# A change to a kernel

A Trainium2 kernel in Tile. Each change is traced through the code before it is run; then its result is given, and at the end why.

## The inputs

From the reference program:

~~~python
D_MODEL = 1024
BATCH = 1
SEQ = 4096
DEPTH = 1
N_META = 16
LRU_WIDTH = 1024
LRU_HEADS = 8
LRU_BLOCK = LRU_WIDTH // LRU_HEADS
CONV_WIDTH = 4
LRU_C = 8.0
RET_HEADS = 8
RET_QK_DIM = 64
RET_V_DIM = 128
RET_QK_WIDTH = RET_HEADS * RET_QK_DIM
RET_WIDTH = RET_HEADS * RET_V_DIM
CHUNK = 128
ROPE_BASE = 10000.0
MIX_WIDTH = LRU_WIDTH + RET_WIDTH
SPLIT_SIZES = (LRU_WIDTH, LRU_WIDTH, RET_QK_WIDTH, RET_QK_WIDTH, RET_WIDTH, RET_WIDTH)
IN_WIDTH = sum(SPLIT_SIZES)
EPS = 1e-6
kernel_name = 'hymba_style_rglru_retention_hybrid'
_first_inputs = setup_inputs
_narrow_inputs = setup_inputs
~~~

The reference program's inputs, by name, type and shape:

~~~text
x: float32 [1, 4096, 1024]
meta_tokens: float32 [16, 1024]
norm_gain: float32 [1, 1024]
w_in: float32 [1, 1024, 5120]
conv_w: float32 [1, 4, 1024]
conv_b: float32 [1, 1024]
w_rg: float32 [1, 8, 128, 128]
b_rg: float32 [1, 1024]
w_ig: float32 [1, 8, 128, 128]
b_ig: float32 [1, 1024]
lru_lambda: float32 [1, 1024]
ret_norm_gain: float32 [1, 1024]
w_out: float32 [1, 2048, 1024]
final_norm_gain: float32 [1024]
~~~

## The kernel

This version passes the check below.

~~~python
import math
from contextlib import ExitStack
import numpy as np
import concourse.bass as bass
import concourse.tile as tile
from concourse import mybir
from concourse._compat import with_exitstack
F32 = mybir.dt.float32
F32R = mybir.dt.float32r
AF = mybir.ActivationFunctionType
ALU = mybir.AluOpType
PSUM = bass.MemoryType.PSUM
DRAM = bass.MemoryType.DRAM
P = 128
D = 1024
KT = D // P
SEQ = 4096
NM = 16
NT = SEQ // P
HEADS = 8
QK = 64
VD = 128
EPS = 1e-6
LW = 1024
TB = 512
NBIG = 28
@with_exitstack
def hybrid_kernel(ctx: ExitStack, tc: tile.TileContext, xa, x, meta, w_in, w_out,
                  w_rg, w_ig, vecs, fgain, trig, trigm, mask, dec, ident, out):
    nc = tc.nc
    store = nc.sync
    cpool = ctx.enter_context(tc.tile_pool(name="const", bufs=1))
    big = ctx.enter_context(tc.tile_pool(name="big", bufs=NBIG))
    raws = ctx.enter_context(tc.tile_pool(name="raws", bufs=6))
    dpool = ctx.enter_context(tc.tile_pool(name="dpool", bufs=1, space=DRAM))
    psp = ctx.enter_context(tc.tile_pool(name="psp", bufs=2, space=PSUM))
    acd = ctx.enter_context(ExitStack())
    mp = acd.enter_context(tc.tile_pool(name="mp", bufs=2))
    ydram = [dpool.tile([P, 16, P], F32, name=f"ydram{n}") for n in range(NT)]
    def const(shape, name, src=None, dtype=F32):
        t = cpool.tile(shape, dtype, name=name)
        if src is not None:
            nc.sync.dma_start(out=t, in_=src)
        return t
    vec = const([P, 10, 8], "vec", vecs)
    gain = vec[:, 0, :]
    pm_half = const([P, 8], "pm_half")
    nc.vector.memset(pm_half, -0.5)
    rstd = const([P, NT + 1], "rstd")
    ssum = const([P, NT + 1], "ssum")
    state = const([P, 2, VD], "state")
    es = const([P, NT, 2], "es")
    er = const([P, NT], "er")
    carry = const([P, 4], "carry")
    hist = const([P, 4, 3], "hist")
    hb = const([P, 2, 8], "hb")
    wsc = const([P, 16], "wsc")
    c4 = const([P, 8], "c4")
    cm2 = const([P, 8], "cm2")
    def rsqrt_mean(dst, src, np_, cols, scale):
        nc.gpsimd.tensor_scalar(dst, src, scale, EPS, op0=ALU.mult, op1=ALU.add)
        nc.gpsimd.tensor_tensor(dst, dst, pm_half[:np_, :cols], op=ALU.pow)
    def channel_constants():
        nc.vector.tensor_scalar(hb, vec[:, 2:4, :], 0.5, None, op0=ALU.mult)
        nc.vector.memset(wsc[:, 0:8], 0.5)
        nc.vector.tensor_scalar(wsc[:, 8:16], vec[:, 5, :], 0.5, None, op0=ALU.mult)
        lam = vec[:, 4, :]
        tmp = {}
        for nm in ("ee", "nabs", "z", "zp", "w", "w2", "acc", "ml", "sp"):
            tmp[nm] = const([P, 8], "lam_" + nm)
        ee, nabs, z, zp, w, w2, acc, ml, sp = tmp.values()
        nc.vector.memset(ee, math.e)
        nc.scalar.activation(nabs, lam, AF.Abs)
        nc.vector.tensor_scalar(nabs, nabs, -1.0, None, op0=ALU.mult)
        nc.gpsimd.tensor_tensor(z, ee, nabs, op=ALU.pow)
        nc.vector.tensor_scalar(zp, z, 2.0, None, op0=ALU.add)
        nc.vector.reciprocal(zp, zp)
        nc.vector.tensor_tensor(w, z, zp, op=ALU.mult)
        nc.vector.tensor_tensor(w2, w, w, op=ALU.mult)
        nc.vector.memset(acc, 1.0 / 19.0)
        for n in range(17, 0, -2):
            nc.vector.tensor_tensor(acc, acc, w2, op=ALU.mult)
            nc.vector.tensor_scalar(acc, acc, 1.0 / n, None, op0=ALU.add)
        nc.vector.tensor_tensor(acc, acc, w, op=ALU.mult)
        nc.vector.tensor_scalar(ml, lam, -1.0, 0.0, op0=ALU.mult, op1=ALU.max)
        nc.vector.scalar_tensor_tensor(sp, acc, 2.0, ml, op0=ALU.mult, op1=ALU.add)
        nc.vector.tensor_scalar(c4, sp, 2.0, None, op0=ALU.mult)
        nc.vector.tensor_scalar(cm2, sp, -4.0, None, op0=ALU.mult)
    def split(src, hi, lo, scale=None):
        if scale is None:
            nc.scalar.activation(hi, src, AF.Identity)
            return nc.vector.tensor_tensor(lo, src, hi.bitcast(F32), op=ALU.subtract)
        else:
            nc.scalar.activation(hi, src, AF.Identity, scale=scale)
            nc.vector.scalar_tensor_tensor(lo, src, scale, hi.bitcast(F32),
                                           op0=ALU.mult, op1=ALU.subtract)
    def mm3(ps, a, b, start, stop):
        (ah, al), (bh, bl) = a, b
        nc.tensor.matmul(ps, ah, bh, start=start, stop=False)
        nc.tensor.matmul(ps, ah, bl, start=False, stop=False)
        nc.tensor.matmul(ps, al, bh, start=False, stop=stop)
    w_lru = w_in.rearrange("(k p) c -> p k c", p=P)
    idf = None
    def lru_weight(ph, b, kind, fast):
        c0 = kind * LW + (4 * ph + b) * P
        raw = raws.tile([P, KT, P], F32, tag="raw", name="lraw")
        lloads.append(nc.sync.dma_start(out=raw, in_=w_lru[:, :, c0:c0 + P]))
        hi = big.tile([P, KT, P], F32R, tag="b", name="lwh")
        lo = big.tile([P, KT, P], F32R, tag="b", name="lwl")
        if fast:
            for k in range(KT):
                split(raw[:, k], hi[:, k], lo[:, k], scale=gain[:, k:k + 1])
        else:
            nc.gpsimd.tensor_tensor(raw, raw, gain.unsqueeze(2).to_broadcast([P, KT, P]), op=ALU.mult)
            split(raw, hi, lo)
        return hi, lo
    def gate_weight(ph):
        raw = raws.tile([P, 2, 4, P], F32, tag="raw", name="graw")
        nc.sync.dma_start(out=raw[:, 0], in_=w_rg[4 * ph:4 * ph + 4].rearrange("h i j -> i h j"))
        nc.sync.dma_start(out=raw[:, 1], in_=w_ig[4 * ph:4 * ph + 4].rearrange("h i j -> i h j"))
        hi = big.tile([P, 2, 4, P], F32R, tag="b", name="gwh")
        lo = big.tile([P, 2, 4, P], F32R, tag="b", name="gwl")
        split(raw, hi, lo)
        return hi, lo
    rws, rxs = {}, {}
    xloads = []
    lloads = []
    def ret_w(ph, kind, k2):
        if (ph, kind, k2) not in rws:
            raw = raws.tile([P, 2, 512], F32, tag="raw", name="cwraw")
            if kind == 0:
                for s in range(2):
                    c0 = 2048 + 512 * s + 256 * ph
                    nc.sync.dma_start(out=raw[:, :, s * 256:(s + 1) * 256],
                                      in_=w_lru[:, 2 * k2:2 * k2 + 2, c0:c0 + 256])
            else:
                c0 = 2048 + 1024 * kind + 512 * ph
                nc.sync.dma_start(out=raw, in_=w_lru[:, 2 * k2:2 * k2 + 2, c0:c0 + 512])
            hi = big.tile([P, 2, 512], F32R, tag="b", name="cwh")
            lo = big.tile([P, 2, 512], F32R, tag="b", name="cwl")
            for k in range(2):
                split(raw[:, k], hi[:, k], lo[:, k], scale=gain[:, 2 * k2 + k:2 * k2 + k + 1])
            rws[ph, kind, k2] = (hi, lo)
        return rws[ph, kind, k2]
    def ret_x(ph, n):
        if (ph, n) not in rxs:
            if n < 0:
                raw = raws.tile([P, KT, NM], F32, tag="raw", name="mraw")
                nc.sync.dma_start(out=raw, in_=xa[:, :, 0:NM])
                xm = big.tile([P, KT, P], F32R, tag="b", name="xm")
                nc.gpsimd.memset(xm.bitcast(F32), 0.0)
                split(raw, xm[:, :, 0:NM], xm[:, :, 32:32 + NM])
                rxs[ph, n] = xm
            else:
                i = next(j for j, tt in enumerate(ttiles) if n in tt[2])
                o = (n - ttiles[i][2][0]) * P + (NM if i == 0 else 0)
                parts = []
                for s, nm in enumerate(("xhi", "xlo")):
                    t = big.tile([P, KT, P], F32R, tag="b", name=nm)
                    nc.sync.dma_start(out=t.bitcast(F32), in_=xsd[i][s][:, :, o:o + P])
                    parts.append(t)
                rxs[ph, n] = tuple(parts)
        return rxs[ph, n]
    wst = [[[dpool.tile([P, 2, 512], F32, name=f"wst{h}_{i}_{g}") for g in range(2)] for i in range(8)]
           for h in range(2)]
    hdram = [dpool.tile([P, D], F32, name=f"hdram{n}") for n in range(NT)]
    def stage_w(h, k):
        r = []
        for kk in (k, k + 4):
            t = raws.tile([P, 2, 512], F32, tag="raw", name="sraw")
            r0 = (8 * h + kk) * P
            nc.sync.dma_start(out=t, in_=w_out[r0:r0 + P, :].rearrange("p (c d) -> p c d", c=2))
            nc.scalar.activation(t, t, AF.Identity, scale=wsc[:, 8 * h + kk:8 * h + kk + 1])
            r.append(t)
        (b11, b12), (b21, b22) = [(t[:, 0], t[:, 1]) for t in r]
        def put(i, src):
            store.dma_start(out=wst[h][i][k // 2][:, k % 2, :], in_=src)
        put(1, b11)
        put(2, b21)
        put(3, b22)
        nc.vector.tensor_tensor(b11, b12, b11, op=ALU.subtract)
        put(5, b11)
        nc.vector.tensor_tensor(b12, b22, b12, op=ALU.subtract)
        put(7, b12)
        nc.vector.tensor_tensor(b22, b22, b11, op=ALU.subtract)
        put(6, b22)
        nc.vector.tensor_tensor(b21, b21, b22, op=ALU.subtract)
        put(4, b21)
    wo = {}
    xwp = osp = gb = None
    chain = []
    def load(out_, in_):
        with ExitStack() as st:
            if chain:
                st.enter_context(tc.issue_after(chain.pop().ins))
            chain.append(nc.sync.dma_start(out=out_, in_=in_))
    ORDER = ((1, 0), (6, 1), (7, 2), (5, 3), (2, 0), (4, 2), (3, 3))
    def out_w(h, i, g):
        if (h, i, g) not in wo:
            raw = raws.tile([P, 2, 512], F32, tag="raw", name="oraw")
            load(raw, wst[h][i][g])
            pool = xwp if i in (3, 4) or (i, g) == (2, 1) else big
            hi = pool.tile([P, 2, 512], F32R, tag="b", name="owh")
            lo = pool.tile([P, 2, 512], F32R, tag="b", name="owl")
            split(raw, hi, lo)
            wo[h, i, g] = (hi, lo)
        return wo[h, i, g]
    class Unit:
        def __init__(self, h, n0, n1):
            self.h, self.n, self.y, self.raw = h, (n0, n1), {}, None
        def load(self):
            self.raw = []
            for n in self.n:
                t = raws.tile([P, 2, 4, P], F32, tag="raw", name="yraw")
                load(t, ydram[n][:, 8 * self.h:8 * self.h + 8, :].rearrange("p (g k) t -> p g k t", g=2))
                self.raw.append(t)
        def operand(self, i):
            if self.raw is None:
                self.load()
            (a11, a12), (a21, a22) = [(t[:, 0], t[:, 1]) for t in self.raw]
            if i == 6:
                if osp is None:
                    self.s1 = mp.tile([P, 4, P], F32, tag="mm", name="s1", bufs=4)
                else:
                    self.s1 = osp.tile([P, 4, P], F32, name="s1")
                nc.vector.tensor_tensor(self.s1, a21, a22, op=ALU.add)
                nc.vector.tensor_tensor(a21, a11, a21, op=ALU.subtract)
                nc.vector.tensor_tensor(a11, self.s1, a11, op=ALU.subtract)
            elif i == 3:
                nc.vector.tensor_tensor(a12, a12, a11, op=ALU.subtract)
            src = {1: a11, 6: a11, 7: a21, 5: getattr(self, "s1", None), 2: a12, 4: a22, 3: a12}[i]
            t = big.tile([P, 2, 4, P], F32R, tag="b", name="yop")
            self.y[i] = t
            return split(src, t[:, 0], t[:, 1])
    def residual(u):
        u.r = []
        for n in u.n:
            t = raws.tile([P, D], F32, tag="raw", name="xres")
            load(t, hdram[n])
            u.r.append(t)
    def late_unit(u):
        return u.h == 1 and u.n[1] == NT - 1
    def product(u, i, b):
        if i == 1:
            u.g = [psp.tile([P, 512], F32, tag=t, name=f"o{t}") for t in "abcd"]
        if i == 7:
            u.x = [osp.tile([P, D], F32, name=f"h{j}") for j in range(2)]
            if late_unit(u):
                residual(u)
        yt, ps = u.y[i], u.g[b]
        more = i in (2, 3, 4)
        for k in range(4):
            hi, lo = out_w(u.h, i, k // 2)
            ah, al = yt[:, 0, k, :], yt[:, 1, k, :]
            bh, bl = hi[:, k % 2], lo[:, k % 2]
            nc.tensor.matmul(ps, ah, bh, start=k == 0 and not more, stop=False, skip_group_check=more)
            nc.tensor.matmul(ps, ah, bl, start=False, stop=False, skip_group_check=more)
            mm = nc.tensor.matmul(ps, al, bh, start=False, stop=k == 3, skip_group_check=more)
        return mm
    def combine(u, i):
        g = u.g
        if i == 1:
            u.u = osp.tile([P, 512], F32, name="u2")
            nc.scalar.copy(out=u.u, in_=g[0])
            return
        if i == 6:
            return nc.vector.tensor_tensor(u.u, u.u, g[1], op=ALU.add)
        x0, x1 = u.x
        if i == 7:
            return nc.vector.tensor_tensor(x1[:, 512:], u.u, g[2], op=ALU.add)
        add = lambda o, p, q: nc.vector.tensor_tensor(o, p, q, op=ALU.add)
        if i == 5:
            return add(x1[:, 512:], x1[:, 512:], g[3])
        if late_unit(u):
            r0, r1 = u.r
            if i == 2:
                add(r0[:, 512:], r0[:, 512:], u.u)
                add(r1[:, :512], r1[:, :512], u.u)
                add(x1[:, 512:], r1[:, 512:], x1[:, 512:])
                return add(x0[:, :512], r0[:, :512], g[0])
            if i == 4:
                op = add(x1[:, :512], r1[:, :512], g[2])
                finished(u, 1, g[2])
            else:
                op = add(x0[:, 512:], r0[:, 512:], g[3])
                finished(u, 0, g[3])
            return op
        if i == 2:
            return nc.scalar.copy(out=x0[:, :512], in_=g[0])
        if i == 4:
            op = add(x1[:, :512], u.u, g[2])
            finished(u, 1, g[2])
        else:
            op = add(x0[:, 512:], u.u, g[3])
            finished(u, 0, g[3])
        return op
    ending = []
    def finished(u, j, sq):
        t, n = u.x[j], u.n[j]
        if u.h == 0:
            nc.gpsimd.dma_start(out=hdram[n], in_=t, accum_op=ALU.add)
            return
        if not late_unit(u):
            nc.gpsimd.dma_start(out=t, in_=hdram[n], accum_op=ALU.add)
        for c in range(2):
            nc.scalar.activation(sq, t[:, 512 * c:512 * c + 512], AF.Square, accum_out=es[:, n, c:c + 1])
        nc.gpsimd.tensor_scalar(er[:, n:n + 1], es[:, n, 0:1], es[:, n, 1:2], D * EPS,
                                op0=ALU.add, op1=ALU.add)
        nc.gpsimd.tensor_tensor(er[:, n:n + 1], er[:, n:n + 1], pm_half[:, 0:1], op=ALU.pow)
        ending.append((t, n))
    def end(keep=0):
        while len(ending) > keep:
            t, n = ending.pop(0)
            nc.vector.scalar_tensor_tensor(t, t, er[:, n:n + 1], gb, op0=ALU.mult, op1=ALU.mult)
            nc.gpsimd.dma_start(out=out[n * P:(n + 1) * P, :], in_=t)
    steps = []
    for h in range(2):
        for grp in [(0, 2)] + [(2 * v,) for v in range(2, 16)]:
            us = [Unit(h, n, n + 1) for n in grp]
            steps += [(u, i, b) for i, b in ORDER for u in us]
    def sweep():
        ready = 0
        for s, (u, i, b) in enumerate(steps):
            while ready < (8 if s < 4 else min(len(steps), max(10, s + 9))):
                v, j, _ = steps[ready]
                if j not in v.y:
                    sp = v.operand(j)
                ready += 1
            if s == 4:
                for j, _ in ORDER:
                    for g in range(2):
                        out_w(0, j, g)
            mm = product(u, i, b)
            if s == 3:
                yield mm, sp
                for v, j, _ in steps[:3]:
                    combine(v, j)
            if s >= 3:
                op = combine(u, i)
            if i == 4 or (i, u.n[0]) == (6, 4):
                with tc.issue_after(op.ins):
                    end(2 if i == 6 else 0)
            if u.h == 0 and u.n[1] == NT - 1:
                for g in range(2):
                    out_w(1, i, g)
        end()
    bounds = [0, NM + 2 * P] + [NM + 4 * P + TB * i for i in range(8)]
    ttiles = []
    for i in range(len(bounds) - 1):
        lo_, hi_ = bounds[i], bounds[i + 1]
        ttiles.append((lo_, hi_ - lo_, list(range(max(0, (lo_ - NM) // P), (hi_ - NM) // P))))
    xsd = [[dpool.tile([P, KT, tt[1]], F32, name=f"xs{i}_{s}") for s in range(2)]
           for i, tt in enumerate(ttiles)]
    rrow = [dpool.tile([1, TB], F32, name=f"rrow{i}") for i in range(len(ttiles))]
    with ExitStack() as ab:
        tp = ab.enter_context(tc.tile_pool(name="ab_t", bufs=1))
        def stats_tile(n):
            xn = raws.tile([P, D], F32, tag="raw", name="xn")
            if n < 0:
                nc.sync.dma_start(out=xn[:NM], in_=meta)
                nc.scalar.activation(xn[:NM], xn[:NM], AF.Square, accum_out=ssum[:NM, NT:NT + 1])
                rsqrt_mean(rstd[:NM, NT:NT + 1], ssum[:NM, NT:NT + 1], NM, 1, 1.0 / D)
                nc.gpsimd.tensor_copy(out=rstd[32:32 + NM, NT:NT + 1], in_=rstd[:NM, NT:NT + 1])
            else:
                nc.sync.dma_start(out=xn, in_=x[n * P:(n + 1) * P, :])
                nc.scalar.activation(xn, xn, AF.Square, accum_out=ssum[:, n:n + 1])
                rsqrt_mean(rstd[:, n:n + 1], ssum[:, n:n + 1], P, 1, 1.0 / D)
        def stats(i):
            t0, T, tiles = ttiles[i]
            if i == 0:
                stats_tile(-1)
            for n in tiles:
                stats_tile(n)
            if i > 0:
                store.dma_start(out=rrow[i][0, :T].rearrange("(n p) -> p n", p=P),
                                in_=rstd[:, tiles[0]:tiles[-1] + 1])
        def load_rb(ph, i):
            t0, T, tiles = ttiles[i]
            rb = mp.tile([P, TB], F32, tag="rb", name="rb", bufs=2)
            if ph == 0 and i == 0:
                pr = psp.tile([P, TB], F32, tag="c", name="pr")
                nc.tensor.matmul(pr[:, 0:NM], rstd[:NM, NT:NT + 1].to_broadcast([NM, P]), idf[:NM, :NM],
                                 start=True, stop=True)
                for j, n in enumerate(tiles):
                    nc.tensor.matmul(pr[:, NM + j * P:NM + (j + 1) * P],
                                     rstd[:, n:n + 1].to_broadcast([P, P]), idf, start=True, stop=True)
                nc.vector.tensor_copy(out=rb[:, :T], in_=pr[:, :T])
                store.dma_start(out=rrow[i][:, :T], in_=rb[0:1, :T])
            else:
                nc.sync.dma_start(out=rb[:, :T],
                                  in_=rrow[i][:, :T].partition_broadcast(P).rearrange("a b c -> a (b c)"))
            return rb
        def load_x(ph, i, k2):
            t0, T, tiles = ttiles[i]
            kk = slice(2 * k2, 2 * k2 + 2)
            if ph == 1 and i > 1:
                parts = []
                for s, nm in enumerate(("xhi", "xlo")):
                    t = big.tile([P, 2, TB], F32R, tag="b", name=nm)
                    nc.sync.dma_start(out=t[:, :, :T].bitcast(F32), in_=xsd[i][s][:, kk, :])
                    parts.append(t)
                return parts
            raw = raws.tile([P, 2, TB], F32, tag="raw", name="xraw")
            xloads.append(nc.sync.dma_start(out=raw[:, :, :T], in_=xa[:, 2 * k2:2 * k2 + 2, t0:t0 + T]))
            hi = big.tile([P, 2, TB], F32R, tag="b", name="xhi")
            lo = big.tile([P, 2, TB], F32R, tag="b", name="xlo")
            if ph == 0 and i == 0 and k2 >= 2:
                nc.scalar.activation(hi[:, :, :T], raw[:, :, :T], AF.Identity)
                nc.gpsimd.tensor_tensor(lo[:, :, :T], raw[:, :, :T], hi[:, :, :T].bitcast(F32), op=ALU.subtract)
            else:
                split(raw[:, :, :T], hi[:, :, :T], lo[:, :, :T])
            return hi, lo
        def keep_x(i, parts):
            with tc.issue_after(lloads[-1].ins):
                for k2, pair in enumerate(parts):
                    for s, t in enumerate(pair):
                        store.dma_start(out=xsd[i][s][:, 2 * k2:2 * k2 + 2, :], in_=t[:, :, :ttiles[i][1]].bitcast(F32))
        def proj(ps, wt, parts, T):
            whi, wlo = wt
            for k in range(KT):
                hi, lo = parts[k // 2]
                mm3(ps[:, :T], (whi[:, k, :], wlo[:, k, :]), (hi[:, k % 2, :T], lo[:, k % 2, :T]),
                    k == 0, k == KT - 1)
        def block_front(ph, i, b, px, rb, T):
            ch = 4 * ph + b
            xl = mp.tile([P, 3 + TB], F32, tag="xlb", name="xlb", bufs=2)
            if i == 0:
                nc.vector.memset(xl[:, 0:3], 0.0)
            else:
                nc.vector.tensor_copy(out=xl[:, 0:3], in_=hist[:, b, :])
            nc.vector.tensor_tensor(xl[:, 3:3 + T], px[:, :T], rb[:, :T], op=ALU.mult)
            nc.vector.tensor_copy(out=hist[:, b, :], in_=xl[:, T:T + 3])
            xc = mp.tile([P, TB], F32, tag="xc", name="xc", bufs=2)
            head = nc.scalar.activation(xc[:, :T], xl[:, 3:3 + T], AF.Identity,
                                 bias=vec[:, 1, ch:ch + 1], scale=vec[:, 9, ch:ch + 1])
            for j in range(3):
                conv = nc.vector.scalar_tensor_tensor(xc[:, :T], xl[:, j:j + T], vec[:, 6 + j, ch:ch + 1],
                                               xc[:, :T], op0=ALU.mult, op1=ALU.add)
            xch = mp.tile([P, TB], F32R, tag="xch", name="xch", bufs=2)
            xcl = mp.tile([P, TB], F32R, tag="xcl", name="xcl", bufs=2)
            split(xc[:, :T], xch[:, :T], xcl[:, :T])
            return xc, xch, xcl, conv, head
        def block_back(ph, gw, st, T):
            b, xc, xch, xcl, pg, rb = st
            ch = 4 * ph + b
            ps = []
            for g in range(2):
                pgt = psp.tile([P, TB], F32, tag="cd"[g], name="pgt")
                mm3(pgt[:, :T], (gw[0][:, g, b, :], gw[1][:, g, b, :]), (xch[:, :T], xcl[:, :T]), True, True)
                ps.append(pgt)
            sg = tp.tile([P, TB], F32, tag="sg", name="sg", bufs=5)
            tg = mp.tile([P, TB], F32, tag="tg", name="tg", bufs=1)
            nc.vector.tensor_tensor(sg[:, :T], pg[:, :T], rb[:, :T], op=ALU.mult)
            nc.scalar.activation(tg[:, :T], sg[:, :T], AF.Tanh, scale=0.5)
            nc.vector.scalar_tensor_tensor(sg[:, :T], tg[:, :T], 1.0, sg[:, :T], op0=ALU.add, op1=ALU.mult)
            a = tp.tile([P, TB], F32, tag="a", name="a", bufs=4)
            t = tp.tile([P, TB], F32, tag="t", name="t", bufs=4)
            m = tp.tile([P, TB], F32, tag="m", name="m", bufs=4)
            nc.scalar.activation(a[:, :T], ps[0][:, :T], AF.Tanh, bias=hb[:, 0, ch:ch + 1], scale=0.5)
            nc.scalar.activation(m[:, :T], ps[1][:, :T], AF.Tanh, bias=hb[:, 1, ch:ch + 1], scale=0.5)
            nc.scalar.activation(t[:, :T], a[:, :T], AF.Tanh, bias=c4[:, ch:ch + 1], scale=c4[:, ch:ch + 1])
            ex = nc.scalar.activation(a[:, :T], a[:, :T], AF.Exp, bias=cm2[:, ch:ch + 1], scale=cm2[:, ch:ch + 1])
            nc.vector.scalar_tensor_tensor(m[:, :T], m[:, :T], 1.0, xc[:, :T], op0=ALU.add, op1=ALU.mult)
            return b, a, t, m, sg, ex
        def tail_roots(backs, T):
            with tc.issue_after(backs[-1][-1].ins):
                for b, a, t, m, sg, ex in backs:
                    nc.scalar.activation(t[:, :T], t[:, :T], AF.Sqrt, scale=0.25)
        def tail(ph, i, back, T, tiles):
            b, a, t, m, sg, ex = back
            ch = 4 * ph + b
            nc.vector.scalar_tensor_tensor(t[:, :T], a[:, :T], 1.0, t[:, :T], op0=ALU.add, op1=ALU.mult)
            nc.vector.tensor_tensor(m[:, :T], m[:, :T], t[:, :T], op=ALU.mult)
            nc.vector.tensor_tensor_scan(t[:, :T], a[:, :T], m[:, :T],
                                         0.0 if i == 0 else carry[:, b:b + 1],
                                         op0=ALU.mult, op1=ALU.add)
            nc.vector.tensor_copy(out=carry[:, b:b + 1], in_=t[:, T - 1:T])
            nc.vector.tensor_tensor(sg[:, :T], sg[:, :T], t[:, :T], op=ALU.mult)
            o = NM if i == 0 else 0
            for j, n in enumerate(tiles):
                store.dma_start(out=ydram[n][:, ch, :], in_=sg[:, o + j * P:o + (j + 1) * P])
        lw, gws, xparts = {}, {}, {}
        def get_w(ph, b, kind, fast=False):
            if (ph, b, kind) not in lw:
                lw[ph, b, kind] = lru_weight(ph, b, kind, fast)
            return lw[ph, b, kind]
        def get_x(ph, i, k2):
            if (ph, i, k2) not in xparts:
                xparts[ph, i, k2] = load_x(ph, i, k2)
            return xparts[ph, i, k2]
        def get_g(ph):
            if ph not in gws:
                gws[ph] = gate_weight(ph)
            return gws[ph]
        last = len(ttiles) - 1
        prev = None
        backs, tails = [], []
        def finish(prev, conv=None):
            nonlocal backs, tails
            ph, gw, st, Tp, pi_, ptiles = prev
            backs.append(block_back(ph, gw, st, Tp))
            if len(backs) == 4:
                tail_roots(backs, Tp)
                tails = [(ph, pi_, bk, Tp, ptiles) for bk in backs]
                backs = []
            if tails and conv is not None:
                with tc.issue_after(conv.ins):
                    tail(*tails.pop(0))
        for ph in range(2):
            for i, (t0, T, tiles) in enumerate(ttiles):
                if ph == 0 and i == 0:
                    wz = big.tile([P, KT, P], F32R, tag="b", name="wz")
                    nc.vector.memset(wz[:, 0:4, :].bitcast(F32), 0.0)
                    pz = psp.tile([P, TB], F32, tag="c", name="pz")
                    for _ in range(12):
                        nc.tensor.matmul(pz, wz[:, 0, :], wz[:, 0:4, :], start=True, stop=True)
                    get_x(0, 0, 0)
                    get_w(0, 0, 0, True)
                parts = [get_x(ph, i, k2) for k2 in range(4)]
                if ph == 0 and i == 0:
                    get_w(0, 0, 1, True)
                    idf = const([P, P], "idf", ident)
                    get_w(0, 1, 0)
                    get_w(0, 1, 1)
                    stats(0)
                rb = None
                for b in range(4):
                    px = psp.tile([P, TB], F32, tag="a", name="px")
                    proj(px, get_w(ph, b, 0), parts, T)
                    pg = psp.tile([P, TB], F32, tag="b", name="pg")
                    proj(pg, get_w(ph, b, 1), parts, T)
                    if rb is None:
                        rb = load_rb(ph, i)
                        gw = get_g(ph)
                        if ph == 0 and i == 0:
                            channel_constants()
                    xc, xch, xcl, conv, head = block_front(ph, i, b, px, rb, T)
                    if prev is not None:
                        finish(prev, conv)
                    if b == (1 if i else 2) and ph == 0 and i < last:
                        with tc.issue_after(head.ins):
                            stats(i + 1)
                    if i == last:
                        if ph == 0:
                            if b == 0:
                                get_w(1, 0, 0)
                                get_w(1, 0, 1)
                            elif b == 1:
                                for k2 in range(3):
                                    get_x(1, 0, k2)
                            elif b == 2:
                                get_x(1, 0, 3)
                                get_g(1)
                        else:
                            if b == 0:
                                for k2 in range(3):
                                    ret_w(0, 0, k2)
                            elif b == 1:
                                ret_w(0, 0, 3)
                                ret_x(0, -1)
                            elif b == 2:
                                ret_x(0, 0)
                                ret_w(0, 1, 0)
                    prev = (ph, gw, (b, xc, xch, xcl, pg, rb), T, i, tiles)
                if (ph == 0) == (i > 1):
                    keep_x(i, parts)
            if ph == 0:
                get_w(1, 1, 0)
                get_w(1, 1, 1)
            else:
                for k2 in range(1, 4):
                    ret_w(0, 1, k2)
        finish(prev)
        while tails:
            tail(*tails.pop(0))
    with ExitStack() as cd:
        tp = cd.enter_context(tc.tile_pool(name="cd_t", bufs=2, reuse_waits="tile"))
        kp = cd.enter_context(tc.tile_pool(name="cd_c", bufs=2, reuse_waits="tile"))
        pads = []
        for nm in ("qbh", "qbl", "sbh", "sbl"):
            t = kp.tile([P, 2, 2, P], F32R, name=nm, bufs=1)
            nc.gpsimd.memset(t.bitcast(F32), 0.0)
            pads.append(t)
        qbh, qbl, sbh, sbl = pads
        def transpose4(dst, src):
            sv = src.rearrange("p (a g e) -> p a g e", a=4, g=4)
            for g in range(4):
                for q in range(4):
                    ins = nc.vector.transpose(dst[32 * g:32 * g + 32, :, 32 * q:32 * q + 32],
                                              sv[32 * q:32 * q + 32, :, g, :])
            return ins
        def state_parts():
            for j in range(2):
                r = slice(64 * j, 64 * j + 64)
                nc.scalar.copy(out=sbh[r, :, j, :], in_=state[r])
                nc.vector.tensor_tensor(sbl[r, :, j, :], state[r], sbh[r, :, j, :].bitcast(F32), op=ALU.subtract)
        late = []
        for ph in range(2):
            wts = {}
            def weights(kind):
                return [ret_w(ph, kind, k2) for k2 in range(4)]
            def proj(kind, xs):
                wt = weights(kind)
                ps = psp.tile([P, 512], F32, tag="abb"[kind], name=f"ps{kind}")
                xh, xl = xs
                for k in range(KT):
                    hi, lo = wt[k // 2]
                    mm3(ps, (xh[:, k, :], xl[:, k, :]), (hi[:, k % 2], lo[:, k % 2]), k == 0, k == KT - 1)
                return ps
            def proj_meta(kind, xm, c0):
                wt = weights(kind)
                ps = psp.tile([P, 512], F32, tag="ab"[kind], name=f"psm{kind}")
                for k in range(KT):
                    for s in range(2):
                        nc.tensor.matmul(ps[:, c0:], xm[:, k, :], wt[k // 2][s][:, k % 2, c0:],
                                         start=(k == 0 and s == 0), stop=(k == KT - 1 and s == 1))
                rm, rm32 = rstd[:NM, NT:NT + 1], rstd[32:32 + NM, NT:NT + 1]
                t = mp.tile([NM, 512], F32, tag="mm", name="mt", bufs=4)
                nc.scalar.activation(t[:, c0:], ps[32:32 + NM, c0:], AF.Identity, scale=rm32)
                r = mp.tile([NM, 512], F32, tag="mm", name="mr", bufs=4)
                nc.vector.scalar_tensor_tensor(r[:, c0:], ps[:NM, c0:], rm, t[:, c0:], op0=ALU.mult, op1=ALU.add)
                return r
            def rope(src, tg, rows, h0, h1, col, dcols):
                nh = h1 - h0
                pv = src[:rows, h0 * QK:h1 * QK].rearrange("p (h d) -> p h d", d=QK)
                m1 = mp.tile([P, 8, QK], F32, tag="tg", name="m1", bufs=1)
                m2 = mp.tile([P, 8, QK], F32, tag="xc", name="m2")
                rd = mp.tile([P, 8, QK], F32, tag="rb", name="rd")
                if col is None:
                    sc = dcols
                else:
                    sc = mp.tile([P, 8], F32, tag="sc", name="sc")
                    nc.gpsimd.tensor_scalar(sc, dcols, rstd[:, col:col + 1], None, op0=ALU.mult)
                nc.vector.tensor_tensor(m1[:rows, h0:h1], pv, tg[:rows, 0:64].unsqueeze(1).to_broadcast([rows, nh, QK]),
                                        op=ALU.mult)
                for s in range(2):
                    nc.vector.tensor_tensor(
                        m2[:rows, h0:h1, 32 * s:32 * s + 32], pv[:, :, 32 - 32 * s:64 - 32 * s],
                        tg[:rows, 64 + 32 * s:96 + 32 * s].unsqueeze(1).to_broadcast([rows, nh, 32]), op=ALU.mult)
                nc.vector.tensor_tensor(m1[:rows, h0:h1], m1[:rows, h0:h1], m2[:rows, h0:h1], op=ALU.add)
                nc.vector.tensor_tensor(rd[:rows, h0:h1], m1[:rows, h0:h1],
                                        sc.unsqueeze(2).to_broadcast([rows, nh, QK]), op=ALU.mult)
                return rd
            def front_qk(n):
                cur = {"n": n, "xs": ret_x(ph, n)}
                tg = mp.tile([P, 128], F32, tag="trig", name="tg")
                with tc.issue_after(xloads[-1].ins):
                    tl = nc.sync.dma_start(out=tg, in_=trig[n])
                with tc.issue_after(tl.ins):
                    if ph == 0:
                        store.dma_start(out=hdram[n], in_=x[n * P:(n + 1) * P, :])
                    elif n % 3 == 2 and n < 24:
                        stage_w(n // 12, n // 3 % 4)
                pqk = proj(0, cur["xs"])
                rd = rope(pqk, tg, P, 0, 8, n, dc[:, 0, :])
                kn = tp.tile([P, 2, 256], F32R, tag="kn", name="kn")
                split(rd[:, 4:8].rearrange("p h d -> p (h d)"), kn[:, 0], kn[:, 1])
                cur["rd"], cur["kn"] = rd, kn
                return cur
            def front_v(cur):
                n = cur["n"]
                pv_ = proj(1, cur["xs"])
                v = mp.tile([P, 512], F32, tag="xc", name="v")
                nc.scalar.activation(v, pv_, AF.Identity, scale=rstd[:, n:n + 1])
                cur["v"] = v
                if n < NT - 1:
                    vh = mp.tile([P, 512], F32R, tag="xch", name="vh")
                    vl = mp.tile([P, 512], F32R, tag="xcl", name="vl")
                    split(v, vh, vl)
                    cur["vs"] = (vh, vl)
            def front_g(cur):
                n = cur["n"]
                pg = proj(2, cur["xs"])
                gs = tp.tile([P, 512], F32, tag="gs", name="gs")
                th = tp.tile([P, 512], F32, tag="th", name="th", bufs=1)
                hr = tp.tile([P, 1], F32, tag="hr", name="hr")
                nc.gpsimd.tensor_scalar(hr, rstd[:, n:n + 1], 0.5, None, op0=ALU.mult)
                nc.scalar.activation(th, pg, AF.Tanh, scale=hr)
                nc.scalar.activation(gs, pg, AF.Identity, scale=rstd[:, n:n + 1])
                nc.vector.scalar_tensor_tensor(gs, th, 1.0, gs, op0=ALU.add, op1=ALU.mult)
                cur["gs"] = gs
                pT = tp.tile([P, 4, P], F32, tag="pT", name="pT", bufs=1)
                cur["tr"] = transpose4(pT, cur["rd"].rearrange("p h d -> p (h d)"))
                qh = tp.tile([P, 4, P], F32R, tag="qh", name="qh")
                ql = tp.tile([P, 4, P], F32R, tag="ql", name="ql")
                split(pT, qh, ql)
                for j in range(2):
                    r = slice(64 * j, 64 * j + 64)
                    nc.scalar.copy(out=qbh[r, :, j, :], in_=pT[r, 0:2, :])
                    nc.scalar.copy(out=qbl[r, :, j, :], in_=ql[r, 0:2, :].bitcast(F32))
                cur["q"] = (qh, ql)
            def back_s(st):
                qh, ql = st["q"]
                pS = psp.tile([P, 4, P], F32, tag="c", name="pS")
                for p2 in range(2):
                    mm3(pS[:, 2 * p2:2 * p2 + 2, :], (qh[:, 2 + p2, :], ql[:, 2 + p2, :]),
                        (qbh[:, p2], qbl[:, p2]), True, True)
                sm = tp.tile([P, 4, P], F32, tag="sm", name="sm")
                nc.vector.tensor_tensor(sm, pS, msk.rearrange("p (h c) -> p h c", c=P), op=ALU.mult)
                st["sm"] = sm
            def back_o(st):
                n, sm, v, kn = st["n"], st["sm"], st["v"], st["kn"]
                qh, ql = st["q"]
                po = psp.tile([P, 4, VD], F32, tag="d", name="po")
                for p2 in range(2):
                    mm3(po[:, 2 * p2:2 * p2 + 2, :], (qh[:, p2, :], ql[:, p2, :]), (sbh[:, p2], sbl[:, p2]),
                        True, False)
                    for j in range(2):
                        h = 2 * p2 + j
                        nc.tensor.matmul(po[:, h, :], sm[:, h, :], v[:, h * VD:(h + 1) * VD],
                                         start=False, stop=(j == 1))
                if n < NT - 1:
                    vh, vl = st["vs"]
                    pkv = psp.tile([P, 2, 2, VD], F32, tag="d", name="pkv")
                    for p2 in range(2):
                        c = slice(p2 * 128, p2 * 128 + 128)
                        c2 = slice(p2 * 256, p2 * 256 + 256)
                        mm3(pkv[:, p2], (kn[:, 0, c], kn[:, 1, c]), (vh[:, c2], vl[:, c2]), True, True)
                    for p2 in range(2):
                        for j in range(2):
                            r = slice(64 * j, 64 * j + 64)
                            nc.vector.scalar_tensor_tensor(state[r, p2, :], state[r, p2, :], dc[r, 2, p2:p2 + 1],
                                                           pkv[r, p2, j, :], op0=ALU.mult, op1=ALU.add)
                    state_parts()
                mv = tp.tile([P, 4, 2], F32, tag="mv", name="mv")
                bs = tp.tile([P, 4, 6], F32, tag="bs", name="bs")
                for h in range(4):
                    nc.vector.bn_stats(bs[:, h, :], po[:, h, :])
                    nc.vector.bn_aggr(mv[:, h, :], bs[:, h, :])
                rs = tp.tile([P, 4], F32, tag="rs", name="rs")
                rsqrt_mean(rs, mv[:, :, 1], P, 4, 1.0)
                nb = tp.tile([P, 4], F32, tag="nb", name="nb")
                nc.gpsimd.tensor_tensor(nb, mv[:, :, 0], rs, op=ALU.mult)
                nc.gpsimd.tensor_scalar(nb, nb, -1.0, None, op0=ALU.mult)
                on = mp.tile([P, 4, VD], F32, tag="xlb", name="on")
                for h in range(4):
                    nc.scalar.activation(on[:, h, :], po[:, h, :], AF.Identity, bias=nb[:, h:h + 1],
                                         scale=rs[:, h:h + 1])
                st["on"] = on
            def back_g(st):
                on = st["on"]
                nc.vector.tensor_tensor(on, on, st["gs"].rearrange("p (h d) -> p h d", d=VD), op=ALU.mult)
            def back_y(st, ph=ph):
                n, on = st["n"], st["on"]
                yt = mp.tile([P, 4, P], F32, tag="mm", name="yt", bufs=4)
                py = psp.tile([P, 4, P], F32, tag="c", name="py")
                for h in range(4):
                    nc.tensor.transpose(py[:, h, :], on[:, h, :], idf)
                nc.scalar.copy(out=yt, in_=py)
                store.dma_start(out=ydram[n][:, 8 + 4 * ph:12 + 4 * ph, :], in_=yt)
            msk = kp.tile([P, 4 * P], F32, tag="msk", name="msk", bufs=1)
            dc = mp.tile([P, 3, 8], F32, tag="dc", name="dc")
            tgm = mp.tile([P, 128], F32, tag="trig", name="tgm")
            weights(0)
            xm = ret_x(ph, -1)
            with tc.issue_after(xloads[-1].ins):
                nc.sync.dma_start(out=tgm[:NM], in_=trigm)
                nc.sync.dma_start(out=dc, in_=dec[ph])
                nc.sync.dma_start(out=msk, in_=mask[ph])
            mk = proj_meta(0, xm, 256)
            cur = front_qk(0)
            rdm = rope(mk, tgm, NM, 4, 8, None, dc[:NM, 1, 4:8])
            mv_ = proj_meta(1, xm, 0)
            vm = mv_
            front_v(cur)
            pkv = psp.tile([P, 2, 2, VD], F32, tag="d", name="pkvm")
            for h in range(4):
                p2, j = divmod(h, 2)
                nc.tensor.matmul(pkv[64 * j:64 * j + 64, p2, j, :], rdm[:NM, 4 + h, :], vm[:, h * VD:(h + 1) * VD],
                                 start=True, stop=True)
            for j in range(2):
                r = slice(64 * j, 64 * j + 64)
                nc.scalar.copy(out=state[r], in_=pkv[r, :, j, :])
            state_parts()
            front_g(cur)
            with tc.issue_after(cur["tr"].ins):
                for st, bg, by in late:
                    bg(st)
                    by(st)
            prev, prev2 = cur, None
            for n in range(1, NT + 1):
                cur = front_qk(n) if n < NT else None
                if n == NT - 1:
                    if ph == 0:
                        for k2 in range(4):
                            ret_w(1, 0, k2)
                    else:
                        for g in range(2):
                            out_w(0, 1, g)
                back_s(prev)
                if cur is not None:
                    front_v(cur)
                if n == NT - 1:
                    if ph == 0:
                        ret_x(1, -1)
                        for k2 in range(4):
                            ret_w(1, 1, k2)
                    else:
                        for g in range(2):
                            out_w(0, 6, g)
                if cur is not None:
                    front_g(cur)
                if n == NT - 1:
                    if ph == 0:
                        ret_x(1, 0)
                    else:
                        for g in range(2):
                            out_w(0, 7, g)
                back_o(prev)
                if ph == 0 and n == NT:
                    late = [(prev2, back_g, back_y), (prev, back_g, back_y)]
                elif prev2 is not None:
                    with tc.issue_after((cur or prev)["tr"].ins):
                        back_g(prev2)
                        back_y(prev2)
                prev, prev2 = cur, prev
            if ph == 1:
                sw = sweep()
                mark, sp = next(sw)
                with tc.issue_after(sp.ins):
                    back_g(prev2)
                with tc.issue_after(mark.ins):
                    back_y(prev2)
    acd.close()
    with ExitStack() as ee_:
        xwp = ee_.enter_context(tc.tile_pool(name="e_w", bufs=10, reuse_waits="tile"))
        osp = ee_.enter_context(tc.tile_pool(name="e_s", bufs=2, reuse_waits="tile"))
        gb = osp.tile([P, D], F32, name="gb", bufs=1)
        nc.sync.dma_start(out=gb, in_=fgain.partition_broadcast(P).rearrange("a b c -> a (b c)"))
        nc.vector.tensor_scalar(gb, gb, math.sqrt(D), None, op0=ALU.mult)
        for _ in sw:
            pass
def _tables():
    f = np.float32
    half = QK // 2
    inv = (10000.0 ** (-np.arange(half, dtype=np.float64) / half)).astype(f)
    ang = (np.arange(NM + SEQ, dtype=f)[:, None] * inv[None, :]).astype(f).astype(np.float64)
    cos, sin = np.cos(ang), np.sin(ang)
    tab = np.concatenate([cos, cos, -sin, sin], axis=1).astype(f)
    trigm = tab[:NM]
    trig = tab[NM:].reshape(NT, P, 128)
    lg = np.log1p(-np.exp2(-5.0 - np.arange(HEADS, dtype=np.float64)))
    idx = np.arange(P, dtype=np.float64)
    mask = np.zeros((2, P, 4, P))
    dec = np.zeros((2, P, 3, 8))
    for h in range(HEADS):
        ph, j = divmod(h, 4)
        ok = idx[None, :] >= idx[:, None]
        mask[ph, :, j, :] = np.where(ok, np.exp(-P * lg[h]), 0.0)
        dec[ph, :, 0, j] = np.exp((idx + 1.0) * lg[h])
        dec[ph, :, 0, 4 + j] = np.exp((P - 1.0 - idx) * lg[h]) * QK ** -0.5
        dec[ph, :NM, 1, 4 + j] = np.exp((NM - 1.0 - idx[:NM]) * lg[h]) * QK ** -0.5
    for ph in range(2):
        for p2 in range(2):
            for j in range(2):
                dec[ph, 64 * j:64 * j + 64, 2, p2] = np.exp(P * lg[4 * ph + 2 * p2 + j])
    return trig, trigm, mask.reshape(2, P, 4 * P).astype(f), dec.astype(f)
def kernel(**inputs):
    import concourse.bacc as _bacc
    from concourse.bass_utils import run_bass_kernel_spmd as _run
    i = {k: np.asarray(v) for k, v in inputs.items()}
    x = i["x"][0]
    col = lambda v: v.reshape(8, P).T
    trig, trigm, mask, dec = _tables()
    vecs = np.stack([col(i["norm_gain"][0]), col(i["conv_b"][0]), col(i["b_rg"][0]), col(i["b_ig"][0]),
                     col(i["lru_lambda"][0]), col(i["ret_norm_gain"][0])]
                    + [col(i["conv_w"][0, j]) for j in range(4)], axis=1)
    arrays = {
        "xa": np.concatenate([i["meta_tokens"], x]).reshape(NM + SEQ, KT, P).transpose(2, 1, 0),
        "x": x,
        "meta": i["meta_tokens"],
        "w_in": i["w_in"][0],
        "w_out": i["w_out"][0],
        "w_rg": i["w_rg"][0],
        "w_ig": i["w_ig"][0],
        "vecs": vecs,
        "fgain": i["final_norm_gain"].reshape(1, D),
        "trig": trig,
        "trigm": trigm,
        "mask": mask,
        "dec": dec,
        "ident": np.eye(P, dtype=np.float32),
    }
    nc = _bacc.Bacc("TRN2", target_bir_lowering=False, num_devices=1)
    feed, args = {}, []
    for name, a in arrays.items():
        a = np.ascontiguousarray(a)
        feed[f"in_{name}_dram"] = a
        args.append(nc.dram_tensor(f"in_{name}_dram", a.shape, mybir.dt.from_np(a.dtype),
                                   kind="ExternalInput").ap())
    args.append(nc.dram_tensor("out_0_dram", (SEQ, D), F32, kind="ExternalOutput").ap())
    with tile.TileContext(nc, schedule_with_timeline_sim=True) as tc:
        hybrid_kernel(tc, *args)
    r = _run(nc, [feed], core_ids=[0])
    return r.results[0]["out_0_dram"].reshape(1, SEQ, D)
~~~

## The check

Each version is built for the chip and then run in the instruction-level simulator with its race detector on. The run must end, and the outputs must be finite and agree with the reference within bounds. A version can fail by a data race, a semaphore race, a deadlock, NaN or inf, wrong values, a read of memory that it has not written, or a refusal by the build. The simulator fills memory that was never written with NaN and refuses most reads of bytes that still belong to an earlier tile. Tile gives a tile its slot at its first write; tiles of one tag take their slots in the order in which the code first writes them, while other ready work may be reordered; a deadlock over slots is found when the kernel is built. The race detector takes semaphore waits and drains, with what follows from them, as order. Queue order serves between TensorE's matmuls and transposes, except in the row-tile case below; on another engine it does not order a compute instruction's write after an earlier compute instruction's read, whatever the distance. It also counts as data races, when nothing orders them, two engines on one PSUM bank and 32-partition quadrant, reads included; two matmuls from different row tiles of one tiling mode into one bank and quadrant; and two Pool instructions in which different Q7 cores both read or both write the same 16 partitions, the cores being counted from each operand's start partition. A wait on an engine's compute instruction covers its earlier compute instructions. Most reads of SBUF or PSUM bytes last written under another tensor's name are refused, padding included.

## Change 1, to the kernel above

~~~diff
--- before.py
+++ after.py
@@ -86,9 +86,10 @@
         nc.vector.scalar_tensor_tensor(sp, acc, 2.0, ml, op0=ALU.mult, op1=ALU.add)
         nc.vector.tensor_scalar(c4, sp, 2.0, None, op0=ALU.mult)
         nc.vector.tensor_scalar(cm2, sp, -4.0, None, op0=ALU.mult)
+    hi_op = [None]
     def split(src, hi, lo, scale=None):
         if scale is None:
-            nc.scalar.activation(hi, src, AF.Identity)
+            hi_op[0] = nc.scalar.activation(hi, src, AF.Identity)
             return nc.vector.tensor_tensor(lo, src, hi.bitcast(F32), op=ALU.subtract)
         else:
             nc.scalar.activation(hi, src, AF.Identity, scale=scale)
@@ -207,7 +208,7 @@
         return wo[h, i, g]
     class Unit:
         def __init__(self, h, n0, n1):
-            self.h, self.n, self.y, self.raw = h, (n0, n1), {}, None
+            self.h, self.n, self.y, self.hi, self.raw = h, (n0, n1), {}, {}, None
         def load(self):
             self.raw = []
             for n in self.n:
@@ -231,7 +232,9 @@
             src = {1: a11, 6: a11, 7: a21, 5: getattr(self, "s1", None), 2: a12, 4: a22, 3: a12}[i]
             t = big.tile([P, 2, 4, P], F32R, tag="b", name="yop")
             self.y[i] = t
-            return split(src, t[:, 0], t[:, 1])
+            lo = split(src, t[:, 0], t[:, 1])
+            self.hi[i] = hi_op[0]
+            return lo
     def residual(u):
         u.r = []
         for n in u.n:
@@ -277,7 +280,10 @@
                 add(r0[:, 512:], r0[:, 512:], u.u)
                 add(r1[:, :512], r1[:, :512], u.u)
                 add(x1[:, 512:], r1[:, 512:], x1[:, 512:])
-                return add(x0[:, :512], r0[:, :512], g[0])
+                op = add(x0[:, :512], r0[:, :512], g[0])
+                square(u, 1, 1, g[0])
+                square(u, 0, 0, g[0])
+                return op
             if i == 4:
                 op = add(x1[:, :512], r1[:, :512], g[2])
                 finished(u, 1, g[2])
@@ -300,19 +306,37 @@
         if u.h == 0:
             nc.gpsimd.dma_start(out=hdram[n], in_=t, accum_op=ALU.add)
             return
-        if not late_unit(u):
+        if late_unit(u):
+            square(u, j, 1 - j, sq)
+            root(t, n)
+        else:
             nc.gpsimd.dma_start(out=t, in_=hdram[n], accum_op=ALU.add)
-        for c in range(2):
-            nc.scalar.activation(sq, t[:, 512 * c:512 * c + 512], AF.Square, accum_out=es[:, n, c:c + 1])
+            adding.append((u, j, sq))
+    adding = []
+    def square(u, j, c, sq):
+        n = u.n[j]
+        nc.scalar.activation(sq, u.x[j][:, 512 * c:512 * c + 512], AF.Square, accum_out=es[:, n, c:c + 1])
+    def root(t, n):
         nc.gpsimd.tensor_scalar(er[:, n:n + 1], es[:, n, 0:1], es[:, n, 1:2], D * EPS,
                                 op0=ALU.add, op1=ALU.add)
         nc.gpsimd.tensor_tensor(er[:, n:n + 1], er[:, n:n + 1], pm_half[:, 0:1], op=ALU.pow)
         ending.append((t, n))
+    def added(mark, keep=0):
+        while len(adding) > keep:
+            u, j, sq = adding.pop(0)
+            with tc.issue_after(mark.ins):
+                for c in range(2):
+                    square(u, j, c, sq)
+            root(u.x[j], u.n[j])
     def end(keep=0):
         while len(ending) > keep:
             t, n = ending.pop(0)
-            nc.vector.scalar_tensor_tensor(t, t, er[:, n:n + 1], gb, op0=ALU.mult, op1=ALU.mult)
-            nc.gpsimd.dma_start(out=out[n * P:(n + 1) * P, :], in_=t)
+            parts = 2 if n >= NT - 2 else 1
+            for c in range(parts):
+                cols = slice(c * D // parts, (c + 1) * D // parts)
+                nc.vector.scalar_tensor_tensor(t[:, cols], t[:, cols], er[:, n:n + 1], gb[:, cols],
+                                               op0=ALU.mult, op1=ALU.mult)
+                (nc.gpsimd if parts == 1 else nc.sync).dma_start(out=out[n * P:(n + 1) * P, cols], in_=t[:, cols])
     steps = []
     for h in range(2):
         for grp in [(0, 2)] + [(2 * v,) for v in range(2, 16)]:
@@ -337,6 +361,8 @@
                     combine(v, j)
             if s >= 3:
                 op = combine(u, i)
+            if i == 7 or (i, u.n[0]) == (1, 4):
+                added(u.hi[i], 2 if i == 1 else 0)
             if i == 4 or (i, u.n[0]) == (6, 4):
                 with tc.issue_after(op.ins):
                     end(2 if i == 6 else 0)
~~~

### Trace

1. The diff, hunk by hunk.
   - `hi_op = [None]`, and `split` with no scale records its ScalarE Identity instruction.
   - `Unit` gains `self.hi`, a dict.
   - `operand` stores `hi_op[0]` under `self.hi[i]` and still returns the VectorE subtract.
   - `combine` for the late unit (h=1, n=(30, 31)) at i=2: two early squares, x1 columns 512: with `sq=g[0]` and x0 columns :512 with `sq=g[0]`.
   - `finished`: the late unit squares one half and takes the root. Other h=1 units issue the accumulating DMA and append to `adding`.
   - New `square`, `root` and `added`. They touch `es`, `er`, the unit's PSUM tiles c and d, and the `osp` tiles h0 and h1.
   - `end`: two half-width outputs through `nc.sync` for n ≥ 30.
   - `sweep`: `added` is called at i=7, and at (1, 4) with keep 2.

2. `hi_op`. Does `self.hi[i]` hold an instruction before its use? `operand` calls `split(src, t[:, 0], t[:, 1])` without scale, so the branch that assigns `hi_op[0]` runs just before the read. In `sweep` the readiness loop reaches at least step s+8, so `u.hi[1]` and `u.hi[7]` exist when used. The instruction is on ScalarE, the engine of the two squares, so the edge in `added` orders them. Closed.

3. Late squares. Which halves are squared, and when are they final? At i=2, x1[:, 512:] has received g[2], g[3] and the residual; x0[:, :512] has r0 and g[0]. The squares write es[:, 31, 1] and es[:, 30, 0]. At i=4, `finished(u, 1, ...)` squares c = 1-1 = 0, which is x1[:, :512], just written. At i=3, `finished(u, 0, ...)` squares c = 1, x0[:, 512:]. All four cells of `es` are filled before their roots.

4. PSUM under the late squares. g[0] is read by the VectorE add and then overwritten by a ScalarE square. Tile tracks that dependency and serializes two engines on one bank. No later product uses b=0 for that unit, since the order after (2,0) is (4,2), (3,3). Closed.

5. Deferred squares and PSUM slots. Tags a to d have two buffers each. A unit U leaves `sq` = g[2] and g[3] in `adding`; the next unit V takes the other slot at its i=1, and `added` runs at V's i=7. The unit after V takes U's slot at its own i=1, later in the code. For the first pair (n=0 and n=2) both slots of c and d are held by the pair, so unit 4 needs one of each. Unit 4 first writes c at product 7 and d at product 5.

6. Those slots with numbers. `steps` for h=1 begins with `grp = (0, 2)`, units U0 and U1 interleaved. The combines at (4,U0), (4,U1), (3,U0), (3,U1) append (U0,1), (U1,1), (U0,0), (U1,0). At unit 4, i=1, `added(u.hi[i], 2)` flushes the first two, releasing both c tiles for product 7. The d tiles are flushed by `added` at i=7, ahead in code of product 5. These squares need the accumulating DMAs, which depend on nothing from unit 4. PSUM closes.

7. The `osp` tiles. `u.x = [osp.tile([P, D], F32, name=f"h{j}") for j in range(2)]` in a pool with `bufs=2`. Does the tag follow the name? The pads loop allocates four live tiles through one variable `t` with `bufs=1` and distinct names, so the name sets the tag. h1 thus has two slots, and so has h0. The first write of x1 is at combine i=7, `add`-ing u.u and g[2] into `x1[:, 512:]`.

8. Who holds h1 when unit 4 arrives? U0.x1 and U1.x1 were first written at their own i=7 combines, filling both slots. Each is released only after its last accessor, which is the output DMA in `end`. Before the change, `finished(u, 1, ...)` appended to `ending` inside the i=4 combine, and `end(0)` followed in the same trip, so (4,U0) and (4,U1) emptied both slots.

9. After the change, the same trips by hand:
   - (4,U0): `adding` = 1, `ending` = 0, so `end(0)` does nothing.
   - (4,U1): `adding` = 2, `ending` = 0, nothing.
   - (3,U0), (3,U1): `adding` = 4.
   - (1,unit 4): keep 2, so U0.x1 and U1.x1 move to `ending`, now length 2.
   - (6,unit 4): `end(2 if i == 6 else 0)` is `end(2)`; `len(ending) > keep` is 2 > 2, false, so nothing is written out.
   - (7,unit 4): the combine writes unit 4's x1, which wants an h1 slot; then `added` brings `ending` to 4.
   - (5), (2): no call of `end`.
   - (4,unit 4): `end(0)` flushes all four.

   So the last accessors of U0.x1 and U1.x1 stand later in the code than the first write of unit 4's x1.

10. Can reordering rescue it? Other ready work may move ahead of a write that waits for a slot. The scaling instruction of U0.x1 needs only er and gb, so by data alone it could move. It is traced inside `with tc.issue_after(op.ins):`, however, where `op` is unit 4's i=4 combine, `op = add(x1[:, :512], u.u, g[2])`. That instruction writes unit 4's own x1 and is on VectorE, as is the `scalar_tensor_tensor` in `end`. The edge places the scaling behind `op`.

11. The chain closes: `op` needs unit 4's x1 slot; the slot needs the release of U0.x1 or U1.x1; each release needs its output DMA; each DMA needs its scaling; each scaling is held behind `op`. No other instruction frees an h1 slot, as h=0 units are finished with theirs through the accumulating DMAs into `hdram` and both slots have since passed to U0 and U1.

12. Cross-check against h0, whose pattern is similar in the passing code. There U0.x0 and U1.x0 also stay in `ending` until (4,unit 4), while unit 4's x0 is first written by the ScalarE copy at i=2. Yet `op` at i=4 writes x1 from u.u and g[2] and never touches x0. It can issue while the copy waits, then the scalings run and h0 frees. This explains why h0 closes and h1 does not.

13. Steady state, had the pair passed: unit 6 needs h1 while unit 4 holds one and the other was freed at (4,unit 4). One unit at a time fits two slots. The cycle is confined to the pair's hand-over.

14. The split output. For n = 30 and 31, `cols` are 0:512 and 512:1024; VectorE scales SBUF tiles and `nc.sync` copies float32 to float32. The Trainium skill, on DMA, limits HWDGE only for casts and accumulation, so this plain copy is legal. The accumulating DMA stays on GpSimd. Closed.

15. Weighing. PSUM reuse, the late squares and the output halves hold. The h1 hand-over is a slot cycle independent of timing: two slots, two unfinished holders, and their finishing work explicitly placed behind a write that needs a third slot. It is met while the kernel is scheduled, before any value is computed. The expected result is a deadlock found at build.

Verdict before the run: it deadlocks (chance of passing: 4 in 100).

### Result

The version deadlocked.

~~~text
DeadlockException: Deadlock detected!
Tile h1_23534 (needed by I-23547, InstTensorTensor from kernel.py::273) is waiting for a slot of tag 'h1' (without tag= or offset=, a tile's tag is its name) of pool 'e_s' (bufs=2); all of that tag's slots are held by h1_23303, h1_23322.
Tile h0_23533 (needed by I-23587, InstTensorCopy from kernel.py::295) is waiting for a slot of tag 'h0' (without tag= or offset=, a tile's tag is its name) of pool 'e_s' (bufs=2); all of that tag's slots are held by h0_23302, h0_23321.
Tile oa_23784 (needed by I-23788, InstMatmult from kernel.py::259) is waiting for a slot of tag 'a' of pool 'psp' (bufs=2); all of that tag's slots are held by oa_23488, oa_23642.
Tile oc_23786 (needed by I-23823, InstMatmult from kernel.py::259) is waiting for a slot of tag 'c' of pool 'psp' (bufs=2); all of that tag's slots are held by oc_23490, oc_23644.
Tile od_23787 (needed by I-23847, InstMatmult from kernel.py::259) is waiting for a slot of tag 'd' of pool 'psp' (bufs=2); all of that tag's slots are held by od_23491, od_23645.
Tile yop_23760 (needed by I-23761, InstActivation from kernel.py::92) is waiting for a slot of tag 'b' of pool 'big' (bufs=28); all of that tag's slots are held by owh_23034, owh_23040, owh_23066, owh_23072, owh_23100, owh_23106, owh_23128, owh_23134, owh_23156, owl_23035, owl_23041, owl_23067, owl_23073, owl_23101, owl_23107, owl_23129, owl_23135, owl_23157, yop_23425, yop_23443, yop_23572, yop_23589, yop_23618, yop_23660, yop_23676, yop_23702, yop_23718, yop_23735.
Tile yraw_24182 (needed by I-24183, InstDMACopy from kernel.py::197) is waiting for a slot of tag 'raw' of pool 'raws' (bufs=6); all of that tag's slots are held by yraw_23756, yraw_23758, yraw_23898, yraw_23900, yraw_24040, yraw_24042.
Tile s1_24061 (needed by I-24062, InstTensorTensor from kernel.py::227) is waiting for a slot of tag 's1' (without tag= or offset=, a tile's tag is its name) of pool 'e_s' (bufs=2); all of that tag's slots are held by s1_23777, s1_23919.
[cut]
~~~

## Trying a fix

Steps 9 to 11 found this fault: h1_23534, needed by I-23547, is unit 4's x1; holders h1_23303 and h1_23322 are the pair's x1 tiles. `end(2 if i == 6 else 0)` must write out both at (6,unit 4), ahead of product 7's combine.

~~~diff
--- before.py
+++ after.py
@@ -366,5 +366,5 @@
             if i == 4 or (i, u.n[0]) == (6, 4):
                 with tc.issue_after(op.ins):
-                    end(2 if i == 6 else 0)
+                    end()
             if u.h == 0 and u.n[1] == NT - 1:
                 for g in range(2):
~~~

At (6,unit 4) `ending` holds the pair's two x1 tiles. Their scalings now follow the i=6 add, which touches no h1 tile, so both slots free before (7,unit 4). The pair's x0 tiles still leave at (4,unit 4), behind an add that needs no h0 slot. No tile is added. The remaining risk is a hidden cycle through the deferred squares, which hold PSUM tags c and d until unit 4's recorded operand instructions; their order closes by hand. Chance of passing: 90 in 100.

The patched version passed the check.

The run confirms that the i=6 call removes the slot cycle and that leaving the `x0` tiles to i=4 is enough; it was not run on a chip. The patch cures the fault for the check and gives up no part of the change. "must write out both" is too strong: by the code, one freed slot would serve unit 4. No call passes `keep` to `end` any more. No run tested the change's other hunks alone.

## Why change 1 failed

Tile's rule, as the message applies it: a tile's first write waits until a slot of its tag is free, and a slot comes free only after its holder's last use. Before the change, `finished` filled `ending` inside the i=4 combine and `end(0)` flushed it in the same trip, so both `x1` tiles of the pair had their scaling and output written in the code ahead of unit 4's i=7.

On a chip. The build stops while the instructions are being ordered, so no program exists and nothing reaches a chip.

The trace in hindsight. The verdict before the run was right; steps 9 to 11 decided it.

Step 1, "the unit's PSUM tiles c and d": for the late unit, `square` also writes `g[0]`, a tile of tag a, as the same step's line on `combine` and step 4 show.

Step 2, "reaches at least step s+8": for s < 4 the bound is 8, so s=3 reaches index 7, which is s+4, and `min(len(steps), ...)` clips the end. Harmless, since `added` first runs at s=4.

Step 5, "takes U's slot at its own i=1": for tags c and d only the `tile` calls stand there. Their first writes come later, at i=7 for c and i=5 for d.

Step 14, "limits HWDGE only for casts and accumulation": the Trainium skill's page "DMA: Bandwidth & Descriptors" also caps descriptors at 65,535 per engine, far above these half tiles.

Step 6 left out that the squares also follow unit 4's `hi` instruction. The message confirms step 7's tag rule. It lists `h0` as waiting too, which step 12 did not trace for the failing version; the patched version still frees the pair's `h0` slots at i=4 and passes, as step 12's argument allows.

To carry over. When a change delays the append to a list of tiles awaiting write-out, recount the list at every flush, including its `keep`, and check that no flush ordered by `issue_after` stands behind an instruction that needs the very slot the flush frees.
